# A change to a kernel

A Trainium2 kernel in raw Bass. Each change is traced through the code before it is run; then its result is given, and at the end why.

## The inputs

From the reference program:

~~~python
D_MODEL = 1024
BATCH = 1
SEQ = 512
DEPTH = 1
CHUNK = 64
HEAD_DIM = 64
N_HEADS_A = 8
N_HEADS_B = 8
WIDTH_A = N_HEADS_A * HEAD_DIM
WIDTH_B = N_HEADS_B * HEAD_DIM
Q_BLOCK = 128
LEFT_CHUNKS = 8
BAND_CHUNKS = LEFT_CHUNKS + 1
BAND = BAND_CHUNKS * CHUNK
REL_CLIP = 128
N_REL = 2 * REL_CLIP + 1
D_FF = 2816
EPS = 1e-6
N_MOD = 9
FORGET_BIAS_CENTER = 3.0
NEG_INF = -1e30
IN_SIZES = (WIDTH_A, WIDTH_A, WIDTH_A, N_HEADS_A, WIDTH_B, WIDTH_B, WIDTH_B, D_MODEL, D_MODEL)
IN_COLS = sum(IN_SIZES)
kernel_name = "hybrid_fox_chunkrel_macaron_block"
_drawn_inputs = setup_inputs
def setup_inputs(seed: int = 0) -> dict:
    key = jax.random.key(seed)
    ks = jax.random.split(key, 24)
    nrm = lambda k, shape, s: jax.random.normal(k, shape, jnp.float32) * s
    L, D = DEPTH, D_MODEL
    return {
        "x": nrm(ks[0], (BATCH, SEQ, D), 1.0),
        "c": nrm(ks[1], (BATCH, D), 1.0),
        "ada_w": nrm(ks[2], (L, D, N_MOD * D), 0.5 * D ** -0.5),
        "ada_b": nrm(ks[3], (L, N_MOD * D), 0.02),
        "norm_ffn1": 1.0 + nrm(ks[4], (L, D), 0.05),
        "ffn1_w_gate": nrm(ks[5], (L, D, D_FF), D ** -0.5),
        "ffn1_w_up": nrm(ks[6], (L, D, D_FF), D ** -0.5),
        "ffn1_w_down": nrm(ks[7], (L, D_FF, D), D_FF ** -0.5),
        "norm_mix": 1.0 + nrm(ks[8], (L, D), 0.05),
        "mix_w_in": nrm(ks[9], (L, D, IN_COLS), D ** -0.5),
        "forget_b": FORGET_BIAS_CENTER + nrm(ks[10], (L, N_HEADS_A), 0.1),
        "branch_gate_b": nrm(ks[11], (L, 2 * D), 0.02),
        "rel_bias": nrm(ks[12], (L, N_HEADS_B, N_REL), 0.5),
        "branch_w_a": nrm(ks[13], (L, WIDTH_A, D), WIDTH_A ** -0.5),
        "branch_w_b": nrm(ks[14], (L, WIDTH_B, D), WIDTH_B ** -0.5),
        "mix_w_out": nrm(ks[15], (L, D, D), D ** -0.5),
        "norm_ffn2": 1.0 + nrm(ks[16], (L, D), 0.05),
        "ffn2_w_gate": nrm(ks[17], (L, D, D_FF), D ** -0.5),
        "ffn2_w_up": nrm(ks[18], (L, D, D_FF), D ** -0.5),
        "ffn2_w_down": nrm(ks[19], (L, D_FF, D), D_FF ** -0.5),
        "final_norm": 1.0 + nrm(ks[20], (D,), 0.05),
    }
def setup_inputs(seed=0):
    import zlib
    import numpy as np
    out = dict(_drawn_inputs(seed))
    spreads = {}
    factors = {'ada_b': 4.029,
     'norm_ffn1': 7.643,
     'norm_mix': 8.0,
     'forget_b': 64.0,
     'branch_gate_b': 50.826,
     'rel_bias': 5.314,
     'norm_ffn2': 7.763}
    for name, (base, spread) in spreads.items():
        noise = np.random.default_rng([zlib.crc32(name.encode()), seed]).standard_normal(out[name].shape)
        drawn = base * np.exp(spread * noise) if base else spread * noise
        out[name] = __import__('jax').numpy.asarray(drawn.astype(out[name].dtype))
    for name, factor in factors.items():
        out[name] = (out[name] * factor).astype(out[name].dtype)
    return out
~~~

## The kernel

This version passes the check below. Parts that the changes do not touch are left out, as marked.

~~~python
from contextlib import ExitStack
import concourse.bass as bass
from concourse import mybir
ALU = mybir.AluOpType
ACT = mybir.ActivationFunctionType
F32 = mybir.dt.float32
F32R = mybir.dt.float32r
BF16 = mybir.dt.bfloat16
ds = bass.ds
P = 128
EPS = 1e-6
NEG_INF = -1e30
BIG = 3.0e38
def hybrid_block(nc, x, c, ada_w, ada_b, norm_ffn1, ffn1_w_gate, ffn1_w_up, ffn1_w_down,
# ... lines 15 to 17 left out
    DT = D // P
    TT = SEQ // P
    FF = ffn1_w_gate.shape[2]
    FT = FF // P
# ... lines 22 to 29 left out
    UT = 8
# ... lines 31 to 37 left out
    U_FA = U_DN1 + 3 * DT
    U_MIX = [U_FA + 1, 0]
# ... lines 40 to 64 left out
    ADA0, ADA1, ADA2 = 4, FT // 2 - 1, DT // 2
# ... lines 66 to 71 left out
    N_LAST = ADA2 * AC2 // P
# ... lines 73 to 75 left out
    assert (ADA0 + ADA1) * AC + ADA2 * AC2 == N_MOD * D
    ctx = ExitStack()
    with ctx:
# ... lines 79 to 125 left out
            adac2 = sb("adac2", [P, ADA2, AC2], stack=in_ffn)
# ... lines 127 to 151 left out
            bias = sb("bias", [P, 2, SEQ], stack=in_mix)
# ... lines 153 to 159 left out
        modrows = prm_in[0:ADA1 * AC // P, :]
# ... lines 161 to 177 left out
        mod_d = nc.dram_tensor("mod_d", [1, ADA1 * AC], F32, kind="Internal").ap()
# ... lines 179 to 206 left out
        ada_step = sem("ada_step")
# ... lines 208 to 210 left out
        ada_sum = sem("ada_sum")
# ... lines 212 to 246 left out
        bias_in = sem("bias_in")
# ... lines 248 to 256 left out
        biased = sem("biased")
# ... lines 258 to 291 left out
        HOME = {U_FA - 3: (pair_of(hH, 6), pair_of(hL, 6)), U_FA - 2: (pair_of(hH, 4), pair_of(hL, 4)),
                U_FA + 2: (wH_y[1][:, :], wL_y[1][:, :]), U_FA + 3: (ptH[:, :UT * P], ptL[:, :UT * P]),
# ... lines 294 to 308 left out
        def sp_ffn(sp, w_gate, w_up, w_down, u_gu, u_dn, ada):
# ... lines 310 to 319 left out
            with sp.Fori(0, DT // 2) as i:
                for k in range(6):
                    k0, n = PARTS[k % 3]
                    sp_load(sp, u_dn, 6, i, k, tiles_of(w_down, ds(i * 2 * P + (k // 3) * P, P), n, k0))
                    if ada and k < 2:
                        sp_ada(sp, ADA1, i, k, i * AC2 + (ADA0 + ADA1) * AC, AC2)
# ... lines 326 to 349 left out
        def _(sp):
# ... lines 351 to 374 left out
            sp_load(sp, U_FA, 0, 0, 0, tiles_of(mix_w_in, slice(OFF_F, OFF_F + P)))
# ... lines 376 to 387 left out
                    sp.dma_start(out[0, t * P:(t + 1) * P, cols], y[:, t, cols]).then_inc(out_sent, 16)
            sp.wait_ge(out_sent, 16 * 2 * TT)
        @block.gpsimd
        def _(pool):
            pool.wait_ge(consts_v, 3)
            nc.gpsimd.affine_select(out=ident[:, :], in_=ident[:, :], compare_op=ALU.not_equal, fill=1.0, base=0,
                                    pattern=[[-1, P]], channel_multiplier=1).then_inc(ident_made, 1)
            def first_rows(b):
                pool.wait_ge(adas_in[b][0], 32)
                nc.gpsimd.tensor_scalar(adasp[:, b, :], adas[:, b, 0, :], csilu[:, 0:1], None, ALU.mult).then_inc(adasp_step, 1)
                for k in range(1, ROWS_P):
                    scaled = sqx[:, 0:AC] if k % 2 else sqx[:, AC:]
                    pool.wait_ge(adasp_step, (b * ROWS_P + k) * 2 - 1 - b)
                    nc.gpsimd.tensor_scalar(scaled, adas[:, b, k, :], csilu[:, k:k + 1], None, ALU.mult).then_inc(adasp_step, 1)
                    pool.wait_ge(adasp_step, (b * ROWS_P + k) * 2 - b)
                    nc.gpsimd.tensor_tensor(adasp[:, b, :], scaled, adasp[:, b, :], ALU.add).then_inc(adasp_step, 1)
            def relative_table():
                pool.wait_ge(unit_done, 2)
                pool.dma_start(rel[:, :], rel_bias[0, :, :]).then_inc(rel_in, 16)
                pool.wait_ge(rel_in, 16)
                half = SEQ + P - (N_REL - 1)
                nc.gpsimd.tensor_copy(relx[:, :half], rel[:, N_REL - 1:N_REL].to_broadcast([HB, half])).then_inc(relx_done, 1)
                nc.gpsimd.tensor_copy(relx[:, half:], rel[:, N_REL - 1:0:-1]).then_inc(relx_done, 1)
                pool.wait_ge(relx_done, 2)
                pool.dma_start(relx_d, relx[:, :]).then_inc(relx_out, 16)
                pool.wait_ge(relx_out, 16)
                pool.dma_start(rels_d[:, :, 0:SEQ + 7], bass.AP(relx_d.tensor, P - 7, [[SEQ + P, HB], [-8, 16], [1, SEQ + 7]])
                               ).then_inc(rels_out, 16)
                pool.wait_ge(rels_out, 16)
            def relative_biases(i):
                skewed = bass.AP(rels_d.tensor, 2 * i * 16 * (SEQ + 8) + 7, [[SEQ + 8, 32], [-1, 8], [1, SEQ]])
                pool.dma_start(relb_d[2 * i:2 * i + 2, :, :].rearrange("h (a b) s -> (h a) b s", b=8), skewed).then_inc(relb_out, 16)
            def biases_b(i):
                pool.wait_ge(biased, 8 * i + START)
                pool.dma_start(bias[:, :, :], relb_d.rearrange("h p s -> p h s")[:, 2 * i:2 * i + 2, :]).then_inc(bias_in, 16)
                pool.wait_ge(bias_in, 16 * (i + 1))
                late = bias[:, :, SEQ - P // 2:]
                nc.gpsimd.affine_select(out=late, in_=late, compare_op=ALU.is_ge, fill=NEG_INF, base=-P // 2,
                                        pattern=[[0, 2], [0, P // 2]], channel_multiplier=1).then_inc(bias_masked, 1)
            def biases_a(i):
                if i:
                    pool.wait_ge(biased, 8 * (PAIRS + i) + START)
                for t in T_ORDER:
                    w = P * (t + 1)
                    pool.dma_start(biasA[:, :, T_OFF[t]:T_OFF[t] + w],
                                   negF_d[2 * i:2 * i + 2, 0:w].partition_broadcast(P)).then_inc(biasA_in, 16)
                pool.wait_ge(biasA_in, 16 * TT * (i + 1))
                for t in T_ORDER:
                    own = biasA[:, :, T_OFF[t] + P * t:T_OFF[t] + P * (t + 1)]
                    nc.gpsimd.affine_select(out=own, in_=own, compare_op=ALU.is_ge, fill=NEG_INF, base=0,
                                            pattern=[[0, 2], [-1, P]], channel_multiplier=1).then_inc(biasA_masked, 1)
            pool.wait_ge(ssq_x, TT)
            for n in range(N_NORMS):
                ts = slice(0, TT) if n in (0, N_NORMS - 1) else HALF_T[(n - 1) % 2]
                pool.wait_ge(ms_done, n + 1)
                nc.gpsimd.tensor_tensor(nrm[:, 1, ts], nrm[:, 0, ts], mhalf[:, ts], ALU.pow).then_inc(pow_done, 1)
                if n == 0:
                    for b in range(ADA0):
                        first_rows(b)
                    pool.wait_ge(pow_done, 1)
                    def row_out(i):
                        pool.wait_ge(mod_done, i + 1 + START)
                        pool.dma_start(mod_d[:, ds(i * AC, AC)], modrow).then_inc(modrow_out, 16)
                    row_out(0)
                    relative_table()
                    for i in range(PAIRS):
                        relative_biases(i)
                        row_out(i + 1)
                    with pool.Fori(PAIRS + 1, ADA1) as i:
                        row_out(i)
                    pool.wait_ge(modrow_out, 16 * ADA1)
                    pool.dma_start(modrows, mod_d.rearrange("a (r n) -> (a r) n", n=P)).then_inc(modrows_in, 16)
                if n == 2:
                    pool.wait_ge(unit_done, U_FA)
# ... lines 462 to 470 stand in the diff
                    biases_b(2)
                    biases_b(3)
                    for i in range(1, PAIRS):
                        biases_a(i)
        @block.scalar
        def _(act):
            def wait_apart(s, v):
                act.wait_ge(s, v)
            def prep(base, stride, i, k, n=UT):
                u = base + k
                if u >= U_END:
                    return
                s = u % 2
                act.wait_ge(raw_in[s], landed(base, stride, i, k))
                if u >= 2:
                    act.wait_ge(unit_done, u - 1 + i * stride)
                nc.scalar.activation(wH[s][:, :n * P], raw[s][:, :n * P], ACT.Copy).then_inc(hi_done, 1)
            def first_prep(u, units):
                r, h, _, landed_in = first_slot(u if u < N_FIRST else u - N_FIRST)
                act.wait_ge(landed_in, 16 if u < N_FIRST else 32)
                if units:
                    act.wait_ge(unit_done, units)
                nc.scalar.activation(h[:, :], r[:, :], ACT.Copy).then_inc(hi_done, 1)
            def prep_home(u, units):
                act.wait_ge(raw_in[u % 2], landed(u, 0, 0, 0))
                act.wait_ge(unit_done, units)
                nc.scalar.activation(home(u)[0], raw[u % 2][:, :], ACT.Copy).then_inc(hi_done, 1)
            def normed():
                for d in range(DT):
                    if d == 2:
                        for u in (2, 3):
                            first_prep(u, 0)
                    act.wait_ge(tmp_done, d + 1)
                    nc.scalar.activation(hH[:, d, :], tmp[:, d % 2, :], ACT.Identity,
                                         bias=mod[:, M_SH[0] + d:M_SH[0] + d + 1]).then_inc(hH_done, 1)
            def half_high(n, e, tiles):
                for d in tiles:
                    act.wait_ge(tmp_done, (2 * n - 1 + e) * DT + d + 1)
                    nc.scalar.activation(hH[:, d, HALF[e]], tmp[:, d % 2, HALF[e]], ACT.Identity,
                                         bias=mod[:, M_SH[n] + d:M_SH[n] + d + 1]).then_inc(hH_done, 1)
            def half_square(m, d, e, nth):
                act.wait_ge(xh_done[m], nth)
                nc.scalar.activation(tmp[:, d % 2, HALF[e]], xT[:, d, HALF[e]], ACT.Square).then_inc(sqh_done[m], 1)
            def gate_up(n, u0, ada):
                def silu(i, k):
                    act.wait_ge(prod_done[n][k // 2], i + START)
                    act.wait_ge(unit_done, i * 4 + u0 + k + 1)
                    nc.scalar.activation(sg[:, k // 2, :], bank[:, k, :], ACT.Silu).then_inc(silu_done[n][k // 2], 1)
                def hi(i, j):
                    wait_apart(prod_done[n][j], i + 1 + START)
                    nc.scalar.activation(actH[:, ds(i * 2 + j, 1), :], pr[:, j:j + 1, :], ACT.Copy).then_inc(actH_done[n], 1)
                for j in range(2):
                    if ada:
                        first_prep(N_FIRST + j, j + 1)
                    else:
                        prep_home(u0 + N_FIRST + j, u0 + (1, N_FIRST)[j])
                    silu(0, 2 * j)
                for j in range(2):
                    hi(0, j)
                with act.Fori(1, FT // 2) as i:
                    for k in range(4):
                        if ada and k == 3:
                            act.wait_ge(ada_step, i * DT)
                            nc.scalar.activation(adacH[:, :], adac[:, :], ACT.Copy).then_inc(ada_hi, 1)
                        prep(u0, 4, i, k + 2)
                        if k % 2 == 0:
                            silu(i, k)
                        else:
                            hi(i, k // 2)
            def squares(m, j, i):
                act.wait_ge(ssqa_done[m], i * 2 + j + START)
                wait_apart(x_done[m][j], i + 1 + START)
                nc.scalar.activation(tmp[:, j:j + 1, :], xT[:, ds(i * 2 + j, 1), :], ACT.Square).then_inc(sq_done[m], 1)
            def down(n, m, u0):
                def body(i):
                    for k in range(6):
                        if not (isinstance(i, int) and n == 1 and k >= 4):
                            prep(u0, 6, i, k + 2, PARTS[(k + 2) % 3][1])
                        if k % 3 == 2:
                            squares(m, k // 3, i)
                            if n == 1:
                                t = ds(i * 2 + k // 3, 1)
                                nc.scalar.activation(xg[:, t, :], xT[:, t, :], ACT.Copy,
                                                     scale=prm[:, ds(i * 2 + (C_NF + k // 3), 1)]).then_inc(xg_done, 1)
                with act.Fori(0, DT // 2 - 1) as i:
                    body(i)
                if n == 1:
                    body(DT // 2 - 1)
            def last_down():
                i, u7 = DT // 2 - 1, U_FA - 3
                prep(U_DN1, 6, i, 2, PARTS[2][1])
                prep_home(u7, U_DN1)
                prep_home(u7 + 1, U_DN1)
                squares(0, 0, i)
                act.wait_ge(raw_in[(u7 + 2) % 2], landed(u7 + 2, 0, 0, 0))
                act.wait_ge(unit_done, u7 - 1)
                nc.scalar.activation(home(u7 + 2)[0][:, :PARTS[2][1] * P], raw[(u7 + 2) % 2][:, :PARTS[2][1] * P],
                                     ACT.Copy).then_inc(hi_done, 1)
                prep_home(U_FA, u7)
                act.wait_ge(ssqa_done[0], DT - 2 + START)
# ... lines 571 to 585 stand in the diff
                act.wait_ge(yH_ready, DT)
                prep_home(U_OUT + 6, U_OUT)
                prep_home(U_OUT + 7, U_OUT)
                squares(1, 0, i)
                prep_home(U_GU2, U_OUT + 5)
                act.wait_ge(ssqa_done[1], 4 + START)
                half_square(1, 5, 0, 1)
                act.wait_ge(ssqa_done[1], 5 + START)
                half_square(1, 6, 0, 2)
                prep_home(U_GU2 + 1, U_OUT)
                act.wait_ge(ssqh_done, 1)
                half_square(1, 7, 0, 3)
                prep_home(U_GU2 + 2, U_OUT)
                half_square(1, 5, 1, 4)
                half_high(2, 0, range(0, 2))
                half_square(1, 6, 1, 5)
                half_high(2, 0, range(2, 4))
                act.wait_ge(ssqh_done, 3)
                half_square(1, 7, 1, 6)
                prep_home(U_GU2 + 3, U_OUT + 6)
                half_high(2, 0, range(4, DT))
                half_high(2, 1, range(DT))
            def forget_exp():
                act.wait_ge(fa_act, 1)
                nc.scalar.activation(fgate[:, 1, :], fgate[:, 0, :], ACT.Exp, scale=-1.0).then_inc(fa_act, 1)
            def forget_logs():
                act.wait_ge(fa_act, 2)
                nc.scalar.activation(fgate[:, 2, :], fgate[:, 1, :], ACT.Ln, bias=1.0).then_inc(fa_act, 1)
                act.wait_ge(fa_act, 3)
                nc.scalar.activation(fgate[:, 4, :], fgate[:, 2, :], ACT.Exp, scale=-1.0).then_inc(fa_act, 1)
            def pairs(br):
                u0 = U_MIX[br]
                def body(i, first=False):
                    for pp in range(2):
                        g = i * 2 + (4 * br + pp)
                        k0 = 5 * pp
                        made = first and pp == 0
                        for k, dst, sc in ((0, qHH, SCALE), (1, kHL, 1.0)):
                            if not made:
                                prep(u0, 10, i, k0 + k + 2)
                            act.wait_ge(s_done, g * 8 + START)
                            act.wait_ge(unit_done, i * 10 + u0 + k0 + k + 1)
                            for other in range(2 - k):
                                for h in range(2):
                                    nc.scalar.activation(dst[head_rows(h ^ other), h, :], bank[head_rows(h), k, :], ACT.Copy,
                                                         scale=sc).then_inc(qhi, 1)
                        if made:
                            forget_exp()
                            prep(u0, 10, i, k0 + 3)
                        act.wait_ge(unit_done, i * 10 + u0 + k0 + 3)
                        nc.scalar.activation(vT[:, :], bank[:, B_V if made else 0, :], ACT.Copy).then_inc(v_copied, 1)
                        if made:
                            forget_logs()
                        prep(u0, 10, i, k0 + 4)
                        for h in range(2):
                            for n, t in enumerate(T_ORDER):
                                w = P * (t + 1)
                                act.wait_ge(biased, g * 8 + (4 * h + n + 1) + START)
                                nc.scalar.activation(prob[:, h, T_OFF[t]:T_OFF[t] + w], prob[:, h, T_OFF[t]:T_OFF[t] + w],
                                                     ACT.Exp, scale=-1.0, bias=negmax[:, h, t:t + 1],
                                                     accum_out=rowsum[:, h, t:t + 1]).then_inc(exp_done, 1)
                            if h == 0:
                                act.wait_ge(v_turned, g + 1)
                                for e in range(2):
                                    nc.scalar.activation(vHL[:, e, :, head_rows(e)], turned_v(e), ACT.Copy).then_inc(vhi, 1)
                        def gate(n):
                            wait_apart(unit_done, i * 10 + u0 + k0 + 4 + n)
                            col = i * 4 + C_GB + ORDER[br] * DT + 2 * pp + n
                            nc.scalar.activation(gbuf[:, ds(i * 4 + 2 * pp + n, 1), :], bank[:, n:n + 1, :], ACT.Identity,
                                                 bias=prm[:, ds(col, 1)]).then_inc(d_free[n], 1)
                        def turned_hi(h):
                            act.wait_ge(pv_done, g * 2 + h + START)
                            for n, cols in enumerate(PIECE_COLS):
                                act.wait_ge(p_turned, g * 4 + (2 * h + n + 1))
# ... lines 660 to 723 left out
            act.wait_ge(unit_done, U_FA + 1)
# ... lines 725 to 743 left out
        def _(dve):
# ... lines 745 to 770 left out
            def ada_row(i):
                dve.wait_ge(ada_sum, i)
# ... lines 773 to 842 left out
            def half_tiles(n, e, d):
                q = 2 * n - 1 + e
                for t in (d, d + 1):
                    scaled(n, q, t, HALF[e], B_BC[e])
                for t in (d, d + 1):
                    low(n, q, t, HALF[e])
            def prep_home(u, n=UT):
                dve.wait_ge(hi_done, u + 1)
                h, l = home(u)
                V.tensor_tensor(l[:, :n * P], raw[u % 2][:, :n * P], f32(h[:, :n * P]), ALU.subtract).then_inc(lo_done, 1)
# ... lines 853 to 895 left out
            def gate_up(n, u0, ada):
# ... lines 897 to 917 left out
                            ada_rows(-1, i, (range(4), range(4, 7), range(7, 8))[k], AC,
                                     adac[:, :].rearrange("p (a n) -> p a n", a=1))
                        if ada and k == 3:
                            ada_row(i)
                for j in range(2):
                    if ada:
                        first_prep(N_FIRST + j)
                    else:
                        prep_home(u0 + N_FIRST + j)
                    product(0, j)
                for j in range(2):
                    lo(0, j)
                if ada:
                    body(1)
                with dve.Fori(1 + int(ada), FT // 2) as i:
                    body(i)
            def residual(m, j, i, b, u):
                dve.wait_ge(unit_done, u)
                V.scalar_tensor_tensor(out=xT[:, ds(i * 2 + j, 1), :], in0=bank[:, b:b + 1, :],
                                       scalar=gres[:, m, ds(i * 2 + j, 1)], in1=xT[:, ds(i * 2 + j, 1), :],
                                       op0=ALU.mult, op1=ALU.add).then_inc(x_done[m][j], 1)
            def add_squares(m, j, i):
                if isinstance(i, int) and 2 * i + j == DT - 1:
                    return
                dve.wait_ge(sq_done[m], i * 2 + j + 1)
                dve.wait_ge(ssqa_done[m], i * 2 + j + START)
                V.tensor_tensor(ssqa[:, :], ssqa[:, :], tmp[:, j, :], ALU.add).then_inc(ssqa_done[m], 1)
            def down(n, m, u0, ada):
                def columns():
                    c0, c1 = ADA0 * AC // P, (ADA0 + ADA1) * AC // P
                    dve.wait_ge(ada_sum, ADA1 + 1)
                    V.tensor_tensor(mod[:, c0:c1], bank[:, B_ADA, 0:c1 - c0], prm[:, C_AB + c0:C_AB + c1], ALU.add).then_inc(mod_done, 1)
                    dve.wait_ge(mod_done, ADA1 + 1 + START)
                    V.tensor_scalar(gres[:, 0, :], mod[:, M_G[0]:M_G[0] + DT], 0.5, None, ALU.mult).then_inc(cols_done, 1)
                    scale_columns(1, C_NM)
                    V.tensor_copy(gres[:, 1, :], mod[:, M_G[1]:M_G[1] + DT]).then_inc(cols_done, 1)
                    dve.wait_ge(cols_done, 3)
                def body(i):
                    for k in range(6):
                        if ada and isinstance(i, int) and i == 0 and k == 2:
                            columns()
                        if k % 3 == 2:
                            residual(m, k // 3, i, 5 + k // 3, i * 6 + u0 + k + 1)
                        if not (isinstance(i, int) and n == 1 and k >= 4):
                            prep(u0, 6, i, k + 2, PARTS[(k + 2) % 3][1])
                        if k % 3 == 2:
                            add_squares(m, k // 3, i)
                        if ada and k in (1, 3):
                            ada_rows(ADA1, i, range(4 * (k // 2), 4 * (k // 2) + 4), AC2, adac2[:, ds(i, 1), :])
                if ada:
                    body(0)
                with dve.Fori(int(ada), DT // 2 - 1) as i:
                    body(i)
                if not ada:
                    body(DT // 2 - 1)
            def last_down():
                i, u7 = DT // 2 - 1, U_FA - 3
                def ada_half(q):
                    ada_rows(ADA1, i, range(4 * q, 4 * q + 4), AC2, adac2[:, i:i + 1, :])
                prep(U_DN1, 6, i, 2, PARTS[2][1])
                prep_home(u7)
                ada_half(0)
                prep_home(u7 + 1)
                residual(0, 0, i, 5, u7)
                add_squares(0, 0, i)
                prep_home(u7 + 2, PARTS[2][1])
                prep_home(U_FA)
                ada_half(1)
                half_residual(0, DT - 1, 0, 1, B_DOWN[0])
            def to_mix():
                mean_squares(1, HALF_T[0])
                diagonals(1, HALF_T[0])
                prep_home(U_FA + 1)
# ... lines 991 to 1004 stand in the diff
            def to_ffn():
                i = DT // 2 - 2
                prep_home(U_OUT + 6)
                residual(1, 0, i, 0, U_OUT + 5)
                prep_home(U_OUT + 7)
                add_squares(1, 0, i)
                half_residual(1, 5, 0, 1, B_OUT[0][0])
                half_add(5, 0, 1)
                prep_home(U_GU2)
                half_residual(1, 6, 0, 2, B_OUT[0][1])
                half_add(6, 0, 2)
                half_residual(1, 7, 0, 3, B_OUT[0][2])
                prep_home(U_GU2 + 1)
                mean_squares(3, HALF_T[0])
                prep_home(U_GU2 + 2)
                half_residual(1, 5, 1, U_OUT + 6, B_OUT[1][0])
                diagonals(3, HALF_T[0])
                half_add(5, 1, 4)
                dve.wait_ge(gs_done, 2)
                dve.wait_ge(bc_done, 4)
                half_tiles(2, 0, 0)
                half_residual(1, 6, 1, U_OUT + 7, B_OUT[1][1])
                half_add(6, 1, 5)
                half_tiles(2, 0, 2)
                half_residual(1, 7, 1, U_OUT + 8, B_OUT[1][2])
                prep_home(U_GU2 + 3)
                half_tiles(2, 0, 4)
                mean_squares(4, HALF_T[1])
                half_tiles(2, 0, 6)
                diagonals(4, HALF_T[1])
                dve.wait_ge(bc_done, 5)
                for d in range(0, DT, 2):
                    half_tiles(2, 1, d)
            def forget_sums():
                z = fgate
                dve.wait_ge(fa_act, 2)
                V.tensor_scalar(z[:, 0, :], z[:, 1, :], 1.0, -1.0, ALU.add, ALU.add).then_inc(fa_sem, 1)
                dve.wait_ge(fa_sem, 2)
                V.tensor_tensor(z[:, 5, :], z[:, 1, :], z[:, 0, :], ALU.subtract).then_inc(fa_sem, 1)
                dve.wait_ge(fa_act, 3)
                dve.wait_ge(d_free[0], 3)
                dve.wait_ge(fa_sem, 3)
                V.tensor_tensor(z[:, 0, :], z[:, 2, :], z[:, 3, :], ALU.add).then_inc(fa_sem, 1)
                dve.wait_ge(fa_act, 4)
                V.tensor_tensor(z[:, 5, :], z[:, 5, :], z[:, 4, :], ALU.mult).then_inc(fa_sem, 1)
                dve.wait_ge(fa_sem, 5)
                V.tensor_tensor(z[:, 0, :], z[:, 0, :], z[:, 5, :], ALU.add).then_inc(fa_sem, 1)
                dve.wait_ge(fa_sem, 6)
                V.tensor_tensor_scan(z[:, 5, :], ones[0:HA, 0:1].to_broadcast([HA, SEQ]), z[:, 0, :], 0.0,
                                     ALU.mult, ALU.add).then_inc(negF_done, 1)
            def pairs(br):
                u0 = U_MIX[br]
                def body(i, first=False):
                    for pp in range(2):
                        g = i * 2 + (4 * br + pp)
                        k0 = 5 * pp
                        made = first and pp == 0
                        if made:
                            dve.wait_ge(qL_zeroed, 1)
                        else:
                            prep(u0, 10, i, k0 + 2)
                        for h in range(2):
                            dve.wait_ge(qhi, g * 6 + 4)
                            V.scalar_tensor_tensor(out=qL[head_rows(h), h, :], in0=bank[head_rows(h), 0, :], scalar=SCALE,
                                                   in1=f32(qHH[head_rows(h), h, :]), op0=ALU.mult, op1=ALU.subtract).then_inc(d_free[0], 1)
                        for h in range(2):
                            dve.wait_ge(qhi, g * 6 + 5 + h)
                            V.tensor_tensor(kHL[head_rows(1 - h), h, :], bank[head_rows(h), 1, :], f32(kHL[head_rows(h), h, :]),
                                            ALU.subtract).then_inc(d_free[1], 1)
                        prep(u0, 10, i, k0 + 3)
                        prep(u0, 10, i, k0 + 4)
                        def biased_scores(h):
                            for n, t in enumerate(T_ORDER):
# ... lines 1078 to 1182 left out
            dve.wait_ge(ada_sum, ADA1 + 2)
            V.tensor_tensor(mod[:, N_MOD * DT - N_LAST:], bank[:, B_LAST, 0:N_LAST],
                            prm[:, C_AB + N_MOD * DT - N_LAST:C_AB + N_MOD * DT], ALU.add).then_inc(mod_done, 1)
            dve.wait_ge(mod_done, ADA1 + 2 + START)
# ... lines 1187 to 1212 left out
        def _(pe):
# ... lines 1214 to 1279 left out
            def part(u, b, tiles, q, e):
                pe.wait_ge(lo_done, u + 1 + FREE)
                wh, wl = home(u)
                for t in tiles:
                    pe.wait_ge(hL_done, q * DT + t + 1)
                    cols = slice(t * P, (t + 1) * P)
                    ins = three(bank[:, b, HALF[e]], (wh[:, cols], wl[:, cols]), (hH[:, t, HALF[e]], hL[:, t, HALF[e]]),
                                t == 0, t == DT - 1)
                return ins
            def half_squares(m, e, q):
                if m == 0:
                    pe.wait_ge(ssqa_done[0], DT - 1 + START)
                else:
                    pe.wait_ge(ssqh_done, 2 * e + 2)
                if e:
                    pe.wait_ge(ms_done, q)
                ts = range(e * TT // 2, (e + 1) * TT // 2)
                for t in ts:
                    T.matmul(bank[:, B_SSQ, t:t + 1], ssqa[:, t * P:(t + 1) * P], ones[:, 0:1], start=t == ts[0], stop=False)
                pe.wait_ge(sqh_done[m], (e + 1) * (1, 3)[m])
                for t in ts:
                    ins = T.matmul(bank[:, B_SSQ, t:t + 1], tmp[:, 1, t * P:(t + 1) * P], ones[:, 0:1], start=False, stop=t == ts[-1])
                ins.then_inc(ssq_ps, 1)
# ... lines 1303 to 1307 left out
            def ada_sums(i):
# ... lines 1309 to 1311 left out
                T.matmul(bank[0:1, B_ADA, :], onesr[:, 0:1], adacL[:, :], start=False, stop=True).then_inc(ada_sum, 1)
            def last_sums(cols):
                pe.wait_ge(ada_step, DT * (ADA1 + ADA2))
                for n in cols:
                    b, e = n // (AC2 // P), n % (AC2 // P)
                    ins = T.matmul(bank[:, B_LAST, n:n + 1], adac2[:, b, e * P:(e + 1) * P], ones[:, 0:1], start=True, stop=True)
                return ins
# ... lines 1319 to 1324 left out
                    ins = T.matmul(bank[:, B_SSQ, t:t + 1], tmp[:, 1, t * P:(t + 1) * P], ones[:, 0:1], start=False, stop=t == TT - 1)
                ins.then_inc(ssq_ps, 1)
            def dummies(n):
                for _ in range(n):
                    T.matmul(bank[:, B_IDLE, 0:2 * P], ident[:, :].bitcast(BF16)[:, 0:P], ident[:, :].bitcast(BF16), start=True, stop=True)
            def spread():
                pe.wait_ge(diag_done, 1)
                for t in range(TT):
                    ins = T.matmul(bank[:, B_BC[0], t * P:(t + 1) * P], ones[:, :], diag[:, t, :], start=True, stop=True)
                ins.then_inc(bc_done, 1)
            def gate_up(n, u0, ada):
                def body(i, k0):
                    for k in range(k0, 4):
                        pe.wait_ge((silu_done, prod_done)[k % 2][n][k // 2], i + START)
                        h_unit(i * 4 + u0 + k, (u0 + k) % 2, bank[:, k, :]).then_inc(unit_done, 1)
                    if ada:
                        ada_sums(i)
                if ada:
                    first_units()
                with pe.Fori(1, FT // 2) as i:
                    body(i, 0)
            def down(n, m, u0, ada):
                def body(i):
                    for k in range(6):
                        k0, cnt = PARTS[k % 3]
                        j = k // 3
                        if k % 3 == 0:
                            pe.wait_ge(x_done[m][j], i + START)
                        pe.wait_ge(actL_done[n], k0 + cnt + START)
                        u = i * 6 + u0 + k
                        pe.wait_ge(lo_done, u + 1 + FREE)
                        for q in range(cnt):
                            f = k0 + q
                            ins = three(bank[:, 5 + j, :], tile((u0 + k) % 2, q), (actH[:, f, :], actL[:, f, :]),
                                        f == 0, f == FT - 1)
                        ins.then_inc(unit_done, 1)
                        if ada and isinstance(i, int) and k == 1:
                            pe.wait_ge(modrows_in, 16)
                            pe.wait_ge(mod_done, ADA1 + START)
                            rows = ADA1 * AC // P
                            T.transpose(bank[:, B_ADA, :rows], modrows, ident[:rows, :rows]).then_inc(ada_sum, 1)
                if ada:
                    body(0)
                with pe.Fori(int(ada), DT // 2 - int(ada)) as i:
                    body(i)
            def last_down():
                i, u6, u7 = DT // 2 - 1, U_FA - 6, U_FA - 3
                pe.wait_ge(x_done[0][0], i + START)
                for k in range(3):
                    k0, cnt = PARTS[k]
                    pe.wait_ge(lo_done, u6 + k + 1 + FREE)
                    for n in range(cnt):
                        ins = three(bank[:, 5, :], tile((u6 + k) % 2, n), (actH[:, k0 + n, :], actL[:, k0 + n, :]),
                                    k0 + n == 0, k0 + n == FT - 1)
                    ins.then_inc(unit_done, 1)
                def some(k, tiles, e, start, stop):
                    wh, wl = home(u7 + k)
                    for n in tiles:
                        f = PARTS[k][0] + n
                        cols = slice(n * P, (n + 1) * P)
                        ins = three(bank[:, B_DOWN[e], HALF[e]], (wh[:, cols], wl[:, cols]), (actH[:, f, HALF[e]], actL[:, f, HALF[e]]),
                                    start and n == tiles[0], stop and n == tiles[-1])
                    return ins
                pe.wait_ge(x_done[0][1], i + START)
                for k in range(3):
                    pe.wait_ge(lo_done, u7 + k + 1 + FREE)
                    ins = some(k, range(PARTS[k][1]), 0, k == 0, k == 2)
                ins.then_inc(half_done[0], 1)
                pe.wait_ge(x_done[0][0], i + 1 + START)
                some(2, range(0, 3), 1, True, False)
                half_squares(0, 0, 1)
                some(2, range(3, 6), 1, False, False).then_inc(unit_done, 1)
                some(1, range(UT), 1, False, False).then_inc(unit_done, 1)
                half_spread(1, 0)
# ... lines 1399 to 1418 stand in the diff
                for ub in (f, q, k):
                    part(*ub, range(4, DT), 2, 1).then_inc(unit_done, 1)
                pe.wait_ge(lo_done, U_FA + 4 + FREE)
                wh, wl = home(U_FA + 3)
                for t in range(DT):
                    cols = slice(t * P, (t + 1) * P)
                    ins = three(bank[:, B_V, :], (wh[:, cols], wl[:, cols]), (hH[:, t, :], hL[:, t, :]), t == 0, t == DT - 1)
                ins.then_inc(unit_done, 1)
            def to_ffn():
                u4 = U_OUT + 4
                pe.wait_ge(x_done[1][0], 2 + START)
                h_unit(u4, u4 % 2, bank[:, 0, :]).then_inc(unit_done, 1)
                def some(n, tiles, e):
                    wh, wl = home(u4 + 1 + n)
                    for t in tiles:
                        cols = slice(t * P, (t + 1) * P)
                        ins = three(bank[:, B_OUT[e][n], HALF[e]], (wh[:, cols], wl[:, cols]), (hH[:, t, HALF[e]], hL[:, t, HALF[e]]),
                                    t == 0, t == DT - 1)
                    return ins
                pe.wait_ge(x_done[1][1], 2 + START)
                for n in range(3):
                    pe.wait_ge(lo_done, u4 + n + 2 + FREE)
                    some(n, range(DT), 0).then_inc(half_done[1], 1)
                some(0, range(0, 4), 1)
                half_squares(1, 0, 3)
                some(0, range(4, DT), 1).then_inc(unit_done, 1)
                some(1, range(0, 4), 1)
                half_spread(3, 0)
                some(1, range(4, DT), 1).then_inc(unit_done, 1)
                pe.wait_ge(xh_done[1], 4)
                some(2, range(DT), 1).then_inc(unit_done, 1)
                def units(us, tiles, e):
                    for u in us:
                        ins = part(U_GU2 + u, u, tiles, 3 + e, e)
                        if e and tiles[-1] == DT - 1:
                            ins.then_inc(unit_done, 1)
                units((0, 1, 2), (0, 1), 0)
                units((0, 1, 2), (2, 3), 0)
                half_squares(1, 1, 4)
                units((0, 1, 2), (4, 5), 0)
                units((3,), range(0, 6), 0)
                half_spread(4, 1)
                units(range(N_FIRST), (6, 7), 0)
                for t in (0, 2):
                    units(range(N_FIRST), (t, t + 1), 1)
                for u in range(N_FIRST):
                    units((u,), range(4, DT), 1)
            def pairs(br):
                u0 = U_MIX[br]
                def body(i, first=False):
                    for pp in range(2):
                        g = i * 2 + (4 * br + pp)
                        k0 = 5 * pp
                        def unit(k, b, ks=range(DT)):
                            return h_unit(i * 10 + u0 + k0 + k, (u0 + k0 + k) % 2, bank[:, b, :], ks)
                        def flat(hh):
                            return bank[:, S_BANK[hh]:S_BANK[hh] + 3, :].rearrange("p a b -> p (a b)")
                        def scores():
                            for hh in range(2):
                                pe.wait_ge(o_ready[hh], g + START)
                            for t in T_ORDER:
                                w = P * (t + 1)
                                cols = slice(t * P, (t + 1) * P)
                                if made and t == T_ORDER[-1]:
                                    pe.wait_ge(v_copied, 1)
                                for hh in range(2):
                                    o = flat(hh)[:, T_OFF[t]:T_OFF[t] + w]
                                    T.matmul(o, qHH[:, hh, cols], kHL[:, hh, :w], start=True, stop=False)
                                for hh in range(2):
                                    o = flat(hh)[:, T_OFF[t]:T_OFF[t] + w]
                                    T.matmul(o, qL[:, hh, cols], kHL[:, hh, :w], start=False, stop=True).then_inc(s_done, 1)
                        def turn(hh):
                            pe.wait_ge(p_ready, g * 8 + (4 * hh + 4))
# ... lines 1492 to 1632 left out
~~~

## The check

Each version is built for the chip and then run in the instruction-level simulator with its race detector on. The run must end, and the outputs must be finite and agree with the reference within bounds. A version can fail by a data race, a semaphore race, a deadlock, NaN or inf, wrong values, a read of memory that it has not written, or a refusal by the build. The simulator fills memory that was never written with NaN and refuses most reads of bytes that still belong to an earlier tile. The race detector takes semaphore waits and drains, with what follows from them, as order. Queue order serves between TensorE's matmuls and transposes, except in the row-tile case below; on another engine it does not order a compute instruction's write after an earlier compute instruction's read, whatever the distance. It also counts as data races, when nothing orders them, two engines on one PSUM bank and 32-partition quadrant, reads included; two matmuls from different row tiles of one tiling mode into one bank and quadrant; and two Pool instructions in which different Q7 cores both read or both write the same 16 partitions, the cores being counted from each operand's start partition. A wait on an engine's compute instruction covers its earlier compute instructions. Most reads of SBUF or PSUM bytes last written under another tensor's name are refused, padding included.

## Change 1, to the kernel above

~~~diff
--- before.py
+++ after.py
@@ -462,9 +462,9 @@
                     nc.gpsimd.memset(f32(qL[:, :, :]), 0.0).then_inc(qL_zeroed, 1)
                     pool.wait_ge(relb_out, 16 * PAIRS)
                     biases_b(0)
+                    biases_b(1)
                     pool.wait_ge(negF_done, 1)
                     pool.dma_start(negF_d, fgate[:, 5, :]).then_inc(negF_out, 16)
-                    biases_b(1)
                     pool.wait_ge(negF_out, 16)
                     pool.wait_ge(unit_done, U_FA + 3)
                     biases_a(0)
@@ -571,15 +571,13 @@
                 half_square(0, DT - 1, 0, 1)
             def to_mix():
                 prep_home(U_FA + 1, U_FA - 2)
-                half_high(1, 0, range(0, 2))
+                half_high(1, 0, range(0, 4))
                 act.wait_ge(ada_step, DT * (ADA1 + ADA2))
                 prep_home(U_FA + 2, 0)
-                half_high(1, 0, range(2, 4))
                 half_square(0, DT - 1, 1, 2)
                 act.wait_ge(unit_done, U_FA)
-                half_high(1, 0, range(4, 6))
+                half_high(1, 0, range(4, DT))
                 prep_home(U_FA + 3, U_FA)
-                half_high(1, 0, range(6, DT))
                 half_high(1, 1, range(DT))
             def to_ffn():
                 i = DT // 2 - 2
@@ -991,14 +989,14 @@
                 dve.wait_ge(gs_done, 1)
                 dve.wait_ge(bc_done, 2)
                 half_tiles(1, 0, 0)
+                half_tiles(1, 0, 2)
                 prep_home(U_FA + 2)
-                half_tiles(1, 0, 2)
                 half_residual(0, DT - 1, 1, U_FA, B_DOWN[1])
                 half_tiles(1, 0, 4)
-                prep_home(U_FA + 3)
                 mean_squares(2, HALF_T[1])
                 half_tiles(1, 0, 6)
                 diagonals(2, HALF_T[1])
+                prep_home(U_FA + 3)
                 dve.wait_ge(bc_done, 3)
                 for d in range(0, DT, 2):
                     half_tiles(1, 1, d)
@@ -1399,20 +1397,17 @@
                 some(0, range(UT), 1, False, True).then_inc(unit_done, 1)
             def to_mix():
                 f, q, k = (U_FA, B_FA), (U_FA + 1, 0), (U_FA + 2, 1)
-                part(*f, (0, 1), 1, 0)
-                last_sums(range(0, 4))
-                part(*q, (0, 1), 1, 0)
-                last_sums(range(4, 12))
-                part(*f, (2, 3), 1, 0)
-                part(*q, (2, 3), 1, 0)
-                half_squares(0, 1, 2)
+                for t in range(0, DT, 2):
+                    part(*f, (t, t + 1), 1, 0)
+                    last_sums(range(2 * t, 2 * t + 2))
+                    part(*q, (t, t + 1), 1, 0)
+                    if t == 2:
+                        half_squares(0, 1, 2)
+                    ins = last_sums(range(2 * t + 2, 2 * t + 4))
+                ins.then_inc(ada_sum, 1)
                 part(*k, range(0, 4), 1, 0)
-                last_sums(range(12, N_LAST)).then_inc(ada_sum, 1)
-                for ub in (f, q, k):
-                    part(*ub, (4, 5), 1, 0)
                 half_spread(2, 1)
-                for ub in (f, q, k):
-                    part(*ub, (6, 7), 1, 0)
+                part(*k, range(4, DT), 1, 0)
                 for t in (0, 2):
                     for ub in (f, q, k):
                         part(*ub, (t, t + 1), 2, 1)
~~~

### Trace

1. The diff, in order.
 - Pool: `biases_b(1)` goes ahead of the `negF_done` wait and the `negF_d` DMA. Touches `bias`, `bias_in`, `bias_masked`, `biased`, `negF_out`.
 - ACT `to_mix`: `half_high(1, 0, ...)` is regrouped from 0-2, 2-4, 4-6, 6-8 into 0-4 (before the `ada_step` wait) and 4-8 (after `unit_done >= U_FA`, before `prep_home(U_FA + 3)`). Touches `hH`, `tmp`, `hi_done`.
 - DVE `to_mix`: `half_tiles(1, 0, 2)` goes ahead of `prep_home(U_FA + 2)`; `prep_home(U_FA + 3)` goes after `diagonals(2)`.
 - PE `to_mix`: f and q parts run through all eight tiles, interleaved with `last_sums` two columns at a time; k follows, split 0-4 and 4-8 around `half_spread(2, 1)`. Touches `B_FA`, banks 0 and 1, `B_LAST`, `B_SSQ`, `B_BC[1]`, `ada_sum`.

2. Pool. `biases_b(1)` waits `biased >= 8 + START`, so all eight score tiles of pair 0 must have read `bias`. That is its own write-after-read guard, and it does not depend on the `negF` steps. `bias_in` is still awaited at 32 for the second DMA, and the increments keep their order.

3. Could Pool now block what pair 0 needs? `negF_d` feeds `biases_a`. The first, `biases_a(0)`, stood after `biases_b(1)` before the change too. Pair 0 needs `bias_masked` from `biases_b(0)`, already issued. `forget_sums` on DVE waits `fa_act`, `fa_sem` and `d_free[0]`, none from Pool. Pairs g = 0 to 3 use `bias`, since `biases_a(i)` waits `8 * (PAIRS + i)`. No printed wait closes a cycle. The printed code has no other writer of `fgate[:, 5, :]`, so the later DMA reads the same bytes.

4. PE column count. FT = 22 gives ADA1 = 10, and ADA2 = 4. With AC = 512 the assertion needs 14 * 512 + 4 * AC2 = 9216, so AC2 = 512 and N_LAST = 16. The loop gives t = 0: 0-2, 2-4; t = 2: 4-6, 6-8; t = 4: 8-10, 10-12; t = 6: 12-14, 14-16. All sixteen columns are written once. `ins` is then the matmul of column 15, and `ada_sum` goes from ADA1 + 1 to ADA1 + 2 once, as DVE expects.

5. Does a `last_sums` matmul with `start=True` destroy an open f, q or k accumulation? The Trainium skill's PSUM page says such a matmul clears the written bits of its whole bank in the quadrants it touches. In the passing code `last_sums(0..4)` stood between f(0,1) and f(2,3), `last_sums(4..12)` between q(0,1) and q(2,3), and `last_sums(12..)` between k(0..4) and k(4,5). Correct sums there mean `B_LAST` is none of those three banks. `half_squares` was likewise inside open f and q groups, and `half_spread(2, 1)` inside open k; both nestings remain, and f and q are now closed before the spread.

6. Is `B_LAST` in the bank DVE reads as `B_SSQ`? Formerly columns 12-15 were written after `half_squares`, needing only hL tiles up to 3 and `lo_done` for U_FA + 2, so nothing ordered them with DVE's `mean_squares(2)`. A shared bank would have been a reported conflict. `half_residual` reading `B_DOWN[1]` was likewise unordered with the first twelve columns and with f and q. Those banks are therefore apart. `B_BC[1]` is still written after `half_squares`, whose `sqh_done` wait follows ACT's square and thus DVE's `half_residual`.

7. hH and hL as homes. `HOME` puts unit U_FA - 3 in hH/hL tiles 6-7 and U_FA - 2 in tiles 4-5. May ACT now write hH 2-3 too early? `last_down` on PE reads `some(2)`, then `some(1)`, issues `half_spread(1, 0)`, then `some(0)`. DVE waits `bc_done` 2 before any tile, so `some(2)` and `some(1)` are over. Only tiles 6-7 remain in use, and ACT's `act.wait_ge(unit_done, U_FA)` stands before `half_high(1, 0, range(4, DT))`. On DVE `half_residual(0, DT - 1, 1, U_FA, ...)` precedes tiles 4-7; its fourth argument is the unit wait. Closed for both halves.

8. The `ada_step` wait lost from before hH 2-3: ACT waits `tmp_done` of tiles that DVE scales after the last `ada_rows` in its own order, and a wait on a compute instruction covers the engine's earlier compute instructions. The wait still precedes the write of home(U_FA + 2).

9. Deadlock walk, first part. DVE does tiles 0-1 and 2-3; ACT serves `half_high` 0-4 in between with no other wait, so `low` gets its hH. ACT then finds `ada_step` already full from `last_down` and runs `prep_home(U_FA + 2, 0)`; DVE's counterpart follows its tile 3. DVE `half_residual` needs `unit_done` U_FA, from `last_down` alone. ACT `half_square(0, DT - 1, 1, 2)` then runs.

10. Middle and last. PE at t = 2 needs hL through tile 3 and `lo_done` for U_FA + 1, both earlier on DVE, then reaches `half_squares`, satisfied by step 9. DVE tiles 4-5 need ACT `half_high(4..)`, which follows the square. DVE `mean_squares(2)` gets its sums from PE at t = 2, before PE asks for tile 4. Tiles 6-7 follow, then ACT finishes 4-8 and does `prep_home(U_FA + 3)`. DVE's prep comes after tiles 6-7 and `diagonals`, so there is no reversed pair. PE ends f and q, takes k with U_FA + 2 already prepared, spreads on `diagonals(2)`, and DVE's `bc_done` 3 is met.

11. Counters and buffers. `hi_done` and `lo_done` still rise in order U_FA + 1, + 2, + 3, and raw halves alternate, so the load of U_FA + 3 depends only on U_FA + 1. `tmp` half 1 is written by the square and read by `half_squares` before `bc_done` 3 admits `half_tiles(1, 1, 0)`. The e = 1 groups, which restart the same banks, start only after f, q and k finish e = 0. The homes `wH_y[1]` and `ptH` coexisted with unread `adac2` columns before, as the old k part, which reads `wH_y[1]`, ran ahead of columns 12-15, and no printed wait held ACT's `prep_home(U_FA + 3, U_FA)` behind those columns; ptH is now written later.

12. Left-out lines: the bodies of `scaled`, `low` and `half_spread`, and where `forget_sums` is called. Their arguments keep the same increasing order per engine.

13. Weighing: no fault emerged. The riskiest new access is ACT's early write of hH tiles 2-3 together with tiles 4-7 as former homes; `bc_done` 2 and `act.wait_ge(unit_done, U_FA)` close it. The cross-engine orders agree, so the forecast is a pass.

Verdict before the run: it passes the check (chance of passing: 90 in 100).

### Result

The version failed with a data race.

~~~text
RaceCondition: Single-core race (core 0)
WRITE(bias) without proper synchronization with prior op READ(adac2) which is PE instruction #1901, but this WRITE is only synchronized with PE instructions through #1900. The current op is SDMA packets on SWDGE queue 0 (qPoolDynamic) engines 0,1,2,3,4,5,6,7,8,9,10,11,12,13,14,15 (#18 on engine 0).
Prior Instruction I-5077 :  PE Matmult wait:S[ada_step]>=112 out=[dt.float32@bank_set+1542:[[4096, 128], [1, 1]]] in=[dt.float32@ones_set:[[128, 128], [1, 1]], dt.float32@adac2_set+768:[[2048, 128], [1, 128]]] start_tensor_calc=True stop_tensor_calc=True tile_size=(128, 128) tile_position=(0, 0) 
Current Instruction I-683 :  PL DMACopy wait:S[biased]>=1 out=[dt.float32@bias_set:[[1024, 128], [512, 2], [1, 512]]] in=[dt.float32@relb_d_set:[[512, 128], [65536, 2], [1, 512]]] queue=qPoolDynamic mode=Copy oob_is_err=True cce_op=AluOpType.bypass single_packet=False ant_dge_precooked=False  update:S[bias_in]+=16
~~~

## Trying a fix

The DMA of `biases_b(0)` (`biased` >= 1) writes `bias` over memory where PE #1901 reads `adac2` at element 768. That is block 1, quarter 2: column 6. On this path Pool's only order after `to_mix` work on PE came from `ms_done` >= 3: `mean_squares(2)` follows `half_squares(0, 1, 2)`. Formerly columns 0-11 preceded those squares. The line `if t == 2:` now places them after columns 0-5 and before `ins = last_sums(range(2 * t + 2, 2 * t + 4))`, so Pool knows PE only through #1900. `unit_done` >= U_FA ends in `last_down`. Pool must wait for the sums. `ada_sum` reaches ADA1 + 2 at column 15, and a wait before `qL` is cleared covers `qL`, which likely shares this memory, and keeps the PE order.

~~~diff
--- before.py
+++ after.py
@@ -460,4 +460,5 @@
                 if n == 2:
                     pool.wait_ge(unit_done, U_FA)
+                    pool.wait_ge(ada_sum, ADA1 + 2)
                     nc.gpsimd.memset(f32(qL[:, :, :]), 0.0).then_inc(qL_zeroed, 1)
                     pool.wait_ge(relb_out, 16 * PAIRS)
~~~

`ada_sum` counts ADA1 row sums, one transpose and column 15, the total DVE already awaits, so every `adac2` read in `last_sums` precedes Pool's writes. Pool issues the third `ALU.pow` before the new wait, so `diagonals(2)` is served, and the f and q parts need nothing later from Pool: no cycle appears. A hidden second fault from the regrouped tiles, or from left-out readers of moved data, remains the main risk. Chance of passing: 87 in 100.

The patched version passed the check.

The run confirms that the added wait removes the reported race; the patched version was not run on a chip. That `mean_squares(2)` carries Pool's order from `half_squares` rests on its left-out body, which the try states as fact. The wait cures the fault and keeps the change, but it also holds the clearing of `qL` and waits for columns 12 to 15, which is more than the message asks. The try's guess that `qL` shares this memory is not borne out: the `memset` stands before `biases_b(0)` with the same order after PE, and no race with column 6 was reported on it. Alternatively, `half_squares(0, 1, 2)` could stand before `part(*f, (t, t + 1), 1, 0)` at `t == 6`, which would put columns 0 to 11 before the squares again; this was not run.

## Why change 1 failed

A write to reused bytes must be ordered after the last read of those bytes through the earlier tensor; the check's rule that a wait on an engine's compute instruction covers its earlier compute instructions supplied this order for columns 0 to 11 before the change. Before the change, columns 12 to 15 already stood outside it, so presumably `bias` does not reach their bytes. On a chip the hazard is real: the Trainium skill's architecture page calls unsynchronised access to one memory a hazard.

The trace in hindsight. Step 1 left `adac2` out of what the PE change touches. What step 2 says is true but incomplete: it tested only `biases_b(1)` against its own `biased` guard and never asked what orders `biases_b(0)` after the moved PE reads. Steps 4 to 6 followed `last_sums` only through its column count and its PSUM output, leaving its operand `adac2[:, b, e * P:(e + 1) * P]` unvisited. Step 11 came nearest, noting unread `adac2` columns, but compared them only with the homes `wH_y[1]` and `ptH`, and argued from columns 12 to 15 although columns 6 to 11 were the ones newly moved past `half_squares`.

The printed `stack=in_ffn` on `adac2` and `stack=in_mix` on `bias` raised the question of shared bytes. Step 13 is false in its forecast and in naming ACT's early write of hH tiles 2-3 with tiles 4-7 as the riskiest new access, because the moved reads of `adac2` were never tested against `bias`.

To carry over. When reads of a buffer are moved later past an instruction whose completion another engine waits on, check every later tensor that may reuse that buffer's bytes, and find the wait that orders its first write of those bytes after the last moved read of them.
